# A change to a kernel

A Trainium2 kernel in raw Bass. Each change is traced through the code before it is run; then its result is given, and at the end why.

## The inputs

From the reference program:

~~~python
D_MODEL = 1024
BATCH = 1
SEQ = 1024
DEPTH = 2
N_MIXERS = 2
EXPAND = 2
D_INNER = EXPAND * D_MODEL
HEAD_SIZE = 64
N_HEADS = D_INNER // HEAD_SIZE
LORA_DECAY = 64
LORA_A = 64
LORA_V = 32
N_LERP = 6
CONV_WIDTH = 3
N_RWKV = (DEPTH + 1) // 2
N_CONV = DEPTH // 2
RMS_EPS = 1e-6
GN_EPS = 64e-5
L2_EPS = 1e-12
DEPTH_2 = 1
D_MIX = D_MODEL
ATT_HEADS = 8
ATT_HEAD_DIM = 64
ATT_WIDTH = ATT_HEADS * ATT_HEAD_DIM
KV_LATENT = 128
IDX_HEADS = 8
IDX_DIM = 32
TOPK_MAX = 256
Q_BLOCK = 128
SSM_WIDTH = D_MIX - ATT_WIDTH
GROUP_CH = 16
N_GROUPS = SSM_WIDTH // GROUP_CH
STATE = 64
DT_MIN = 0.001
DT_MAX = 0.1
LN_EPS = 1e-5
DEEPNORM_ALPHA = (2 * DEPTH_2) ** 0.25
DEEPNORM_BETA = (8 * DEPTH_2) ** -0.25
SPLITS = (ATT_WIDTH, KV_LATENT, IDX_HEADS * IDX_DIM, IDX_DIM, IDX_HEADS, ATT_WIDTH, SSM_WIDTH, SSM_WIDTH)
D_IN = sum(SPLITS)
_drawn_inputs = setup_inputs
def setup_inputs(seed=0):
    out = dict(first_inputs(seed))
    for name, value in second_inputs(seed + 1).items():
        if name != "x":
            out[name + "_2"] = value
    return out
def setup_inputs(seed=0):
    import zlib
    import numpy as np
    out = dict(_drawn_inputs(seed))
    spreads = {}
    factors = {'a_w1': 4.399,
     'a_w2': 4.371,
     'a_lnw': 4.951,
     'a_lnb': 4.961,
     'b_norm': 2.926,
     'final_norm': 2.872,
     'kv_norm_g_2': 8.0,
     'w_uk_2': 3.329,
     'w_uv_2': 2.762,
     'log_dt_2': 64.0,
     'a_re_2': 64.0,
     'a_im_2': 64.0,
     'b_re_2': 64.0,
     'b_im_2': 64.0,
     'c_re_2': 64.0,
     'c_im_2': 64.0,
     'b_glu_2': 64.0,
     'ln_b_2': 5.699}
    for name, (base, spread) in spreads.items():
        noise = np.random.default_rng([zlib.crc32(name.encode()), seed]).standard_normal(out[name].shape)
        drawn = base * np.exp(spread * noise) if base else spread * noise
        out[name] = __import__('jax').numpy.asarray(drawn.astype(out[name].dtype))
    for name, factor in factors.items():
        out[name] = (out[name] * factor).astype(out[name].dtype)
    return out
~~~

## The kernel

This version passes the check below. Parts that the changes do not touch are left out, as marked.

~~~python
import math
from contextlib import ExitStack
import concourse.bass as bass
from concourse import mybir
F32 = mybir.dt.float32
F32R = mybir.dt.float32r
ACT = mybir.ActivationFunctionType
ALU = mybir.AluOpType
P = 128
SEQ = 1024
D = 1024
DI = 2048
ND = D // P
NF = DI // P
HEAD = 64
HALF = 512
NHALF = SEQ // HALF
CH = 64
NCH = 4
PASS = NCH * CH
NPASS = HALF // PASS
CONV = 3
LORA = 64
RMS_EPS = 1e-6
GN_EPS = 64e-5
# ... lines 26 to 35 left out
        self.nc.all_engine_barrier()
def build_constants(nc, sb, block, s, scratch, base):
    k = dict(base)
# ... lines 39 to 45 stand in the diff
    def _(pool):
        count = [0]
        def step(ins):
            count[0] += 1
            ins.then_inc(s["const_step"], 1)
            pool.wait_ge(s["const_step"], count[0])
        def select(t, compare, base, pattern, mult, fill, blocks=None):
            v = t[:, :] if blocks is None else t[:, :].rearrange("p (a b) -> p a b", b=blocks)
            step(nc.gpsimd.affine_select(out=v, in_=v, compare_op=compare, fill=fill, base=base,
                                         pattern=pattern, channel_multiplier=mult))
        step(nc.gpsimd.memset(k["ident"][:, :], 0.0))
# ... lines 57 to 63 left out
        def by_head(name, src):
            for hd in range(2):
                r = slice(hd * HEAD, (hd + 1) * HEAD)
                step(nc.gpsimd.tensor_copy(k[name][r, :], src[r, r]))
# ... lines 68 to 70 left out
        step(nc.gpsimd.tensor_tensor(work[:, :], k["ident"][:, :], work[:, :], ALU.add))
# ... lines 72 to 76 left out
        step(nc.gpsimd.tensor_scalar(work[:, :], k["b16"][:, :], -1.0, 0.0, ALU.mult, ALU.add))
        select(work, ALU.is_ge, -1, [[1, P]], -1, 0.0)
        by_head("neg16u", work)
        step(nc.gpsimd.tensor_scalar(work[:, :], k["b16"][:, :], -1.0, 0.0, ALU.mult, ALU.add))
        select(work, ALU.is_ge, -1, [[-1, P]], 1, 0.0)
        by_head("neg16l", work)
        step(nc.gpsimd.tensor_tensor(work[:, :], k["b16"][:, :], k["b32"][:, :], ALU.subtract))
        select(work, ALU.is_ge, -1, [[-1, P]], 1, 0.0)
        by_head("neg32l", work)
        step(nc.gpsimd.tensor_tensor(work[:, :], k["b32"][:, :], k["b64"][:, :], ALU.subtract))
# ... lines 87 to 93 stand in the diff
def rwkv_block(nc, d, x1t, base):
    with ExitStack() as ctx:
        def sb(name, shape, dt=F32):
            return ctx.enter_context(nc.sbuf_tensor("a_" + name, shape, dt))
        s = Semaphores(nc, "a_")
        bank = [ctx.enter_context(nc.psum_tensor(f"a_bank{i}", [P, HALF], F32)) for i in range(8)]
# ... lines 100 to 109 left out
        yT = sb("yT", [P, NF, HALF])
        wt = sb("wt", [P, 4, ND, P])
        wo = [wt[:, 2 * i:2 * i + 2, :, :].rearrange("p a b c -> p (a b) c") for i in range(2)]
# ... lines 113 to 119 stand in the diff
            pair[i]["AR"] = sb(f"p{i}_AR", [P, NCH, 2, CH])
            pair[i]["pc"] = sb(f"p{i}_pc", [P, NVEC])
        trs = sb("trs", [P, 4, NCH, CH])
        tr = {n: trs[:, i, :, :] for i, n in enumerate("ABVK")}
        xtok = sb("xtok", [P, PASS // P, D])
        sc = {n: sb("sc_" + n, [P, NCH, CH]) for n in ("Arb", "Aak", "Ark", "M32", "M64")}
        iv1, iv2, pr12 = (sb(n, [P, 2, NCH, CH]) for n in ("iv_1", "iv_2", "pr_12"))
        iv = {"S1": iv1[:, 0, :, :], "E1": iv1[:, 1, :, :], "S2": iv2[:, 0, :, :], "E2": iv2[:, 1, :, :], "X": sb("iv_X", [P, NCH, CH])}
# ... lines 128 to 134 stand in the diff
        lwa1 = sb("lwa1", [P, ND, 2 * LORA])
        lwa1m = sb("lwa1m", [P, ND, 2 * LORA])
        ends = sb("ends", [P, 4, HALF])
        rows1 = ends[:, 0, 0:P]
        rows2 = ends[:, 0, P:2 * P]
        osb = [ends[:, i, :] for i in range(2)]
        resid = [ends[:, 2 + i, :] for i in range(2)]
        sqt = [t["y"], t["ysq"]]
        xx = [t["yn"], t["sg"]]
# ... lines 144 to 147 left out
        with nc.Block() as block:
            k = build_constants(nc, sb, block, s, [ends[:, 1, i * P:(i + 1) * P] for i in range(4)], base)
            @block.sync
            def _(sp):
                for i, n in enumerate(VEC):
                    src = d[n][0] if n != "a_rk" else d[n][0].rearrange("h n -> (h n)")
                    sp.dma_start(rows1[i * NF:(i + 1) * NF, :], src.rearrange("(r c) -> r c", c=P)).then_inc(s["rows"], 16)
                sp.dma_start(rows2[0:ND, :], d["a_norm"][0].rearrange("(r c) -> r c", c=P)).then_inc(s["rows"], 16)
                sp.dma_start(rows2[ND:7 * ND, :], d["a_mu"][0].rearrange("j (r c) -> (j r) c", c=P)).then_inc(s["rows"], 16)
# ... lines 157 to 159 left out
            def _(pe):
                pe.wait_ge(s["rows"], 16 * (len(VEC) + 2))
                pe.wait_ge(s["const"], 1)
                nv, nd = len(VEC) * NF, 7 * ND
                nc.tensor.transpose(bank[0][:, 0:nv], rows1[0:nv, :], k["ident"][0:nv, 0:nv]).then_inc(s["pg"], 1)
# ... lines 165 to 171 stand in the diff
                nc.vector.memset(S_all[:, :, :], 0.0)
                nc.vector.memset(lwa2[:, :, :], 0.0).then_inc(s["lwa2_zero"], 1)
                nc.vector.memset(S4[:, 0, :], 0.0).then_inc(s["prk"], 1)
                nc.vector.memset(S4[:, 1, :], 0.0).then_inc(s["pv"], 1)
                nc.vector.memset(S4[:, 2, :], 0.0).then_inc(s["bv"], 1)
                nc.vector.memset(S4[:, 3, :], 0.0).then_inc(s["xT"], 1)
                nc.vector.memset(S4[:, 4, :], 0.0).then_inc(s["bdR"], 1)
# ... lines 179 to 190 left out
            def _(act):
                act.wait_ge(s["const"], 1)
                nc.scalar.activation(t["y"][:, 0:1], k["ident"][:, 0:1], ACT.Copy).then_inc(s["bonus_out"], 1)
                nc.scalar.activation(t["ysq"][:, 0:1], k["ident"][:, 0:1], ACT.Copy).then_inc(s["resid"], 2)
        HEADS = [slice(i * HEAD, (i + 1) * HEAD) for i in range(2)]
# ... lines 196 to 208 left out
        with nc.Block() as block:
# ... lines 210 to 239 left out
            def _(pe):
                mm, ident = nc.tensor.matmul, k["ident"]
                def before(ps, h):
                    pe.wait_ge(s["xtok"], 16 * ps + 16)
                    pe.wait_ge(s["dve_pass"], ps + 1)
                    pe.wait_ge(s["osb"], h * ND + 2)
# ... lines 246 to 249 left out
                    for c in range(ND):
                        pe.wait_ge(s["sq"], ps * ND + c + 1)
                        mm(bank[0][:, 0:PASS], k["ones"][:, :], sqt[c % 2][:, :], start=(c == 0), stop=(c == ND - 1)).then_inc(s["sq_used"], 1)
                    m = ps * NF
                    pe.wait_ge(s["wk"], (m + 1) * 48)
                    for c in range(ND):
                        pe.wait_ge(s["xx"], ps * ND + c + 1)
                        h_c, first, last = hT[:, c, 1:PASS + 1], c == 0, c == ND - 1
                        mm(bank[3][:, 0:PASS], lwa1[:, c, :], h_c, start=first, stop=False)
                        mm(bank[3][:, 0:PASS], lwa1m[:, c, :], xx[c % 2][:, :], start=False, stop=last).then_inc(s["lwa_used"], 1)
# ... lines 260 to 263 left out
                def at_tiles():
                    pe.wait_ge(s["const"], 1)
                def columns_of(o, src, col):
                    for c in range(NCH):
                        for rows in HEADS:
                            r = mm(o[rows, c:c + 1], src[rows, c * CH:(c + 1) * CH], col[rows, 0:1], start=True, stop=True)
                    return r
                def rows_of(o, col):
                    for c in range(NCH):
                        for rows in HEADS:
                            r = mm(o[rows, c * CH:(c + 1) * CH], col[rows, c:c + 1].to_broadcast([HEAD, CH]), ident[rows, rows], start=True, stop=True)
                    return r
                def by_head(o, lhs, src):
                    for rows in HEADS:
                        r = mm(o[rows, :], lhs[rows, 0:HEAD], src[rows, :], start=True, stop=True)
                    return r
                def low_rank(m):
# ... lines 281 to 283 left out
                    mm(bank[0][:, PASS:], lwa2[:, 1, :], hwa[:, :], start=True, stop=True).then_inc(s["pwa"], 1)
# ... lines 285 to 299 left out
                def gate(m, lo, hi):
                    if lo == 0:
                        pe.wait_ge(s["wg"], (m + 1) * 16)
                        pe.wait_ge(s["gs"], m + 1)
# ... lines 304 to 306 left out
                def vals(m, lo, hi, bk=1):
                    if lo == 0:
                        pe.wait_ge(s["wv"], (m + 1) * 16)
                        if bk == 1:
                            pe.wait_ge(s["k2"], m + 1)
# ... lines 312 to 314 left out
                def key_norm(m):
                    there = pe.compute_val(m + 1)
                    at_tiles()
                    pe.wait_ge(s["ksq"], there)
                    columns_of(bank[6], t["ksq"], base["ones"]).then_inc(s["pss"], 1)
                def key_norm_out(m):
                    there = pe.compute_val(m + 1)
                    at_tiles()
                    pe.wait_ge(s["rn"], there)
                    rows_of(bank[6], col4["rinv"]).then_inc(s["prinv"], 1)
                def bonus_sum(m, e):
                    there = pe.compute_val(m + 1)
# ... lines 327 to 347 stand in the diff
                    gate(m, 0, ND)
                    receptance(m, 0, ND)
# ... lines 350 to 352 left out
                def step(n, par, p, q, m, p_before=None):
                    bdt, e2 = pair[par], pair[1 - par]
                    ready = pe.compute_val(n + 1)
                    def quad(bk, lhs, rhs, wide=CH, at=0):
                        for c in range(NCH):
# ... lines 358 to 367 stand in the diff
                            what(m, lo, hi)
                    A, R = bdt["AR"][:, :, 0, :], bdt["AR"][:, :, 1, :]
                    V = bdt["v"][:, :].rearrange("p (c n) -> p c n", n=CH)
                    AR = bdt["AR"][:, :, :, :].rearrange("p c w t -> p c (w t)")
                    two = pe.compute_val(n + 2)
                    at_tiles()
                    pe.wait_ge(s["bd"], two)
                    quad(3, bdt["B"], AR, 2 * CH).then_inc(s["N"], 1)
                    quad(4, A, bdt["B"]).then_inc(s["Mm"], 1)
                    two = pe.compute_val(n + 2)
                    at_tiles()
                    pe.wait_ge(s["bonus_out"], two)
                    quad(5, bdt["K"], AR, 2 * CH).then_inc(s["Aak"], 1)
                    chained = pe.compute_val(n * NCH + 1)
                    at_tiles()
                    pe.wait_ge(s["Sc"], chained)
# ... lines 384 to 391 stand in the diff
                    fill(keys, 0, 2)
                    at_tiles()
                    pe.wait_ge(s["S1E1"], ready)
# ... lines 395 to 402 stand in the diff
                    pe.wait_ge(s["Arb_out"], ready)
                    quad(3, iv["E2"], iv["X"]).then_inc(s["pX2"], 1)
                    at_tiles()
                    pe.wait_ge(s["trAB_out"], ready)
# ... lines 407 to 413 stand in the diff
                    pe.wait_ge(s["S4E4"], ready)
                    quad(2, iv["S1"], iv["E1"]).then_inc(s["pE8"], 1)
                    at_tiles()
# ... lines 417 to 419 left out
                    at_tiles()
# ... lines 421 to 425 left out
                    at_tiles()
                    pe.wait_ge(s["X8"], ready)
# ... lines 428 to 434 stand in the diff
                    merged = pe.compute_val(2 * n + 1)
                    at_tiles()
# ... lines 437 to 439 left out
                    at_tiles()
                    pe.wait_ge(s["X32"], ready)
                    quad(4, sc["M64"], iv["X"])
                    turn(4, iv["X"], PASS).then_inc(s["pZY"], 1)
                    at_tiles()
                    pe.wait_ge(s["trVK_out"], ready)
                    quad(7, sc["Aak"], tr["V"]).then_inc(s["pW0"], 1)
# ... lines 447 to 461 left out
                    quad(4, iv["X"], pr["W0"], at=PASS).then_inc(s["pP12"], 1)
                    fill(vals, 2, 5)
                    def heads(bk, at, c, lhs, rhs, start, stop):
                        for rows in HEADS:
                            r = mm(bank[bk][rows, at + c * CH:at + (c + 1) * CH], lhs[rows, c, :], rhs[rows, c, :], start=start, stop=stop)
                        return r
                    at_tiles()
                    pe.wait_ge(s["P12"], ready)
                    quad(3, pr["P1"], tr["B"]).then_inc(s["pG"], 1)
                    if m is not None:
                        unit = pe.compute_val(m + 2)
                        at_tiles()
                        pe.wait_ge(s["bd"], unit)
# ... lines 475 to 482 left out
                    quad(5, pr["P1"], sc["Arb"]).then_inc(s["pR"], 1)
                    fill(vals, 5, ND)
                    if m is not None:
                        gated = pe.compute_val(m + 2)
                        at_tiles()
                        pe.wait_ge(s["gs"], gated)
                    at_tiles()
                    pe.wait_ge(s["G"], ready)
                    for c in range(NCH):
                        if c:
                            states = pe.compute_val(n * NCH + c + 1)
# ... lines 494 to 510 stand in the diff
                            n = h * ND + j * 2 + i
                            pe.wait_ge(s["dve_pass"], (h + 1) * NPASS + 1)
                            pe.wait_ge(s[f"wo{i}"], 16 * (h * (ND // 2) + j) + 16)
                            pe.wait_ge(s["osb"], n + 1)
                            for c in range(NF):
                                mm(bank[i][:, :], wo[i][:, c, :], yT[:, c, :], start=(c == 0), stop=False)
                            pe.wait_ge(s["resid"], n + 3)
                            for b in range(HALF // P):
                                r = mm(bank[i][:, b * P:(b + 1) * P], resid[i][:, b * P:(b + 1) * P], ident[:, :], start=False, stop=(b == HALF // P - 1))
# ... lines 520 to 522 left out
            def _(act):
                a = nc.scalar.activation
                def before(ps, h):
                    act.wait_ge(s["dve_pass"], ps + 1)
                    for i in range(2):
                        act.wait_ge(s[f"x1t{i}"], 16 * (h * (ND // 2)) + 16)
                    for c in range(ND):
# ... lines 530 to 533 left out
                        a(sqt[c % 2][:, :], bank[c][:, 0:PASS], ACT.Square).then_inc(s["sq"], 1)
                    act.wait_ge(s["msq"], ps + 1)
                    a(t["var"][:, :], t["var"][:, :], ACT.Sqrt).then_inc(s["rms"], 1)
# ... lines 537 to 539 left out
                def rates(m, e):
                    act.wait_ge(s["pwa"], m + 1)
                    act.wait_ge(s["pc"], m + 1)
                    act.wait_ge(s["bd"], m + 1)
                    a(t["sg"][:, :], bank[0][:, 0:PASS], ACT.Tanh, bias=e["pc"][:, HW0:HW0 + 1], scale=0.5).then_inc(s["tw"], 1)
                    a(t["as"][:, :], bank[0][:, PASS:], ACT.Tanh, bias=e["pc"][:, HA0:HA0 + 1], scale=0.5).then_inc(s["ta"], 1)
                def decays(m, e):
# ... lines 547 to 549 left out
                    a(t["eN"][:, :], t["Ls"][:, :], ACT.Exp, scale=DECAY).then_inc(s["eLN"], 1)
                def keys(m, e):
                    act.wait_ge(s["pk"], m + 1)
                    a(t["ksq"][:, :], bank[1][:, 0:PASS], ACT.Square, scale=e["pc"][:, KK:KK + 1]).then_inc(s["ksq"], 1)
                    a(t["kk"][:, :], bank[1][:, 0:PASS], ACT.Copy, scale=e["pc"][:, KK:KK + 1]).then_inc(s["kr"], 1)
                def vals(m, e, bk=1):
                    act.wait_ge(s["pv"], m + 2)
                    act.wait_ge(s["bv"], m + 1)
                    a(e["v"][:, :], bank[bk][:, 0:PASS], ACT.Copy).then_inc(s["vcp"], 1)
                def bonus(m, e):
                    act.wait_ge(s["pbon"], m + 1)
                    a(e["bon"][:, :], bank[5][:, 0:PASS], ACT.Copy).then_inc(s["bonus_out"], 1)
                def gate(m, e):
                    act.wait_ge(s["pg"], m + 2)
                    act.wait_ge(s["tail"], m + 1)
                    a(e["gs"][:, :], bank[2][:, 0:PASS], ACT.Tanh, scale=0.5).then_inc(s["tg"], 1)
                def first(m, par, p, ps):
# ... lines 567 to 573 left out
                def step(n, par, p, q, m, p_before=None):
                    e = pair[1 - par]
                    def copy(tile, bk, done, scale=1.0):
# ... lines 577 to 592 stand in the diff
                    copy_two(iv2, 2, "S2E2")
                    act.wait_ge(s["pE4"], ready)
                    act.wait_ge(s["X1"], ready)
                    copy_two(iv1, 7, "S4E4")
                    if m is not None:
# ... lines 598 to 600 left out
                    if m is not None:
# ... lines 602 to 609 left out
                    copy(pr["W0"], 7, "W0c")
                    if m is not None:
                        bonus(m, e)
                        gate(m, e)
                    act.wait_ge(s["pP12"], ready)
                    copy_two(pr12, 4, "P12", scale=-1.0)
# ... lines 616 to 624 stand in the diff
                            n = h * ND + j * 2 + i
                            act.wait_ge(s["dve_pass"], (h + 1) * NPASS + 1)
                            act.wait_ge(s["xres"], 16 * h + 16)
                            act.wait_ge(s["pout"], n + 1)
                            a(resid[i].rearrange("p (b n) -> p b n", n=P), xres[:, :, bass.ds((j * 2 + i) * P, P)], ACT.Copy).then_inc(s["resid"], 1)
                        for i in range(2):
                            n = h * ND + j * 2 + i
                            act.wait_ge(s["osb"], n + 3)
                            nc.scalar.dma_start(x1t[bass.ds((j * 2 + i) * P, P), bass.ds(h * HALF, HALF)], osb[i]).then_inc(s[f"x1t{i}"], 16)
                loops(act, before, first, step, after)
# ... lines 635 to 637 left out
            def _(pool):
# ... lines 639 to 643 left out
                def before(ps, h):
                    for c in range(ND):
# ... lines 646 to 650 left out
                        if c:
                            pool.wait_ge(s["xx"], n)
                        else:
# ... lines 654 to 660 stand in the diff
                        root(n - 1)
                    if m is not None:
                        bonus(m, pair[1 - par])
                    else:
                        root(n)
                loops(pool, before, lambda m, par, p, ps: bonus(m, pair[par]), step, lambda h: None)
            @block.vector
            def _(v):
                tt, ts, stt = nc.vector.tensor_tensor, nc.vector.tensor_scalar, nc.vector.scalar_tensor_tensor
                def before(ps, h):
                    v.wait_ge(s["dve_pass"], ps + 1)
                    v.wait_ge(s["sq_used"], (ps + 1) * ND)
                    v.wait_ge(s["sq"], (ps + 1) * ND)
                    ts(t["var"][:, :], bank[0][:, 0:PASS], 1.0 / D, RMS_EPS, ALU.mult, ALU.add).then_inc(s["msq"], 1)
                    v.wait_ge(s["rms"], ps + 1)
                    nc.vector.reciprocal(t["var"][:, :], t["var"][:, :]).then_inc(s["rs"], 1)
# ... lines 677 to 695 left out
                def rates(m, e):
                    v.wait_ge(s["tw"], m + 1)
                    ts(t["sg"][:, :], t["sg"][:, :], 0.5, 0.5, ALU.mult, ALU.add).then_inc(s["sgw"], 1)
                    v.wait_ge(s["sgw"], m + 1)
                    nc.vector.tensor_tensor_scan(t["Ls"][:, :], k["chunk_keep"][:, :], t["sg"][:, :], 0.0, ALU.mult, ALU.add).then_inc(s["Ls"], 1)
                    v.wait_ge(s["ta"], m + 1)
                    ts(t["as"][:, :], t["as"][:, :], 0.5, 0.5, ALU.mult, ALU.add).then_inc(s["asig"], 1)
                    v.wait_ge(s["Ls"], m + 1)
                    tt(t["eLp"][:, :], t["Ls"][:, :], t["sg"][:, :], ALU.subtract).then_inc(s["Lp"], 1)
                    v.wait_ge(s["asig"], m + 1)
                    v.wait_ge(s["pc"], m + 1)
                    ts(t["k2"][:, :], t["as"][:, :], e["pc"][:, KA:KA + 1], e["pc"][:, OMKA:OMKA + 1], ALU.mult, ALU.add).then_inc(s["kf"], 1)
# ... lines 708 to 711 left out
                def keys(m, e):
                    v.wait_ge(s["kf"], m + 1)
                    v.wait_ge(s["kr"], m + 1)
                    tt(t["k2"][:, :], bank[1][:, 0:PASS], t["k2"][:, :], ALU.mult).then_inc(s["k2"], 1)
                    tt(t["as"][:, :], t["as"][:, :], t["kk"][:, :], ALU.mult).then_inc(s["ka"], 1)
# ... lines 717 to 719 left out
                    tt(t["as"][:, :], t["as"][:, :], t["eN"][:, :], ALU.mult).then_inc(s["kan"], 1)
                    v.wait_ge(s["k2"], m + 1)
                    by_chunk(e["K"], t["k2"], t["eN"])
                def bonus_keys(m, e):
                    v.wait_ge(s["prk"], m + 2)
                    stt(e["bon"][:, :], bank[0][:, 0:PASS], e["pc"][:, RK:RK + 1], t["k2"][:, :], ALU.mult, ALU.mult).then_inc(s["rkp"], 1)
                    side_by_side(e, 1, bank[0][:, 0:PASS], e["eL"]).then_inc(s["bdR"], 1)
                def clamp(m):
                    v.wait_ge(s["pss"], m + 1)
                    ts(col4["ss"][:, :], bank[6][:, 0:NCH], L2_EPS * L2_EPS, None, ALU.max).then_inc(s["ssm"], 1)
                    v.wait_ge(s["ssm"], m + 1)
                    nc.vector.reciprocal(col4["rinv"][:, :], col4["ss"][:, :]).then_inc(s["rn"], 1)
                def unit_keys(m, e):
                    v.wait_ge(s["prinv"], m + 1)
                    v.wait_ge(s["kan"], m + 1)
                    tt(e["B"][:, :, :].rearrange("p c n -> p (c n)"), bank[6][:, 0:PASS], t["as"][:, :], ALU.mult).then_inc(s["bd"], 1)
                def gate(m, e):
                    v.wait_ge(s["tg"], m + 1)
                    ts(e["gs"][:, :], e["gs"][:, :], 0.5, 0.5, ALU.mult, ALU.add).then_inc(s["sgg"], 1)
                    v.wait_ge(s["sgg"], m + 1)
                    tt(e["gs"][:, :], bank[2][:, 0:PASS], e["gs"][:, :], ALU.mult).then_inc(s["gs"], 1)
                def first(m, par, p, ps):
# ... lines 742 to 747 left out
                    unit_keys(m, e)
                    gate(m, e)
                def step(n, par, p, q, m, p_before=None):
# ... lines 751 to 765 stand in the diff
                        v.wait_ge(s["ybv"], n + 1)
                        v.wait_ge(s["gs"], n + 2)
                        o = yT[:, bass.ds(p, 1), bass.ds(q * PASS, PASS)].rearrange("p o n -> p (o n)")
                        tt(o, t["yn"][:, :], e["gs"][:, :], ALU.mult).then_inc(s["tail"], 1)
                    def four(bk):
                        return bank[bk][:, 0:PASS].rearrange("p (c n) -> p c n", n=CH)
                    def same(mask):
                        return k[mask][:, :].unsqueeze(1).to_broadcast([P, NCH, CH])
                    def masked(tile, bk, mask):
                        return tt(tile[:, :, :], four(bk), same(mask), ALU.mult)
# ... lines 776 to 780 left out
                    def masked_heads(tile, bk, w, mask):
                        src = bank[bk][:, :].rearrange("p (c w t) -> p c w t", c=NCH, w=2)
                        return tt(tile[:, :, :], src[:, :, w, :], same(mask), ALU.mult)
                    v.wait_ge(s["N"], ready)
# ... lines 785 to 790 stand in the diff
                    masked(sc["M32"], 4, "neg32l")
                    masked(sc["M64"], 4, "neg64l").then_inc(s["M64"], 1)
                    v.wait_ge(s["Aak"], ready)
# ... lines 794 to 800 stand in the diff
                    if m is not None:
                        rates(m, e2)
                    add_to_x("X4", "pX4", "X2")
                    if p_before is not None:
                        tail(n - 1, e2, p_before)
                    add_to_x("X8", "pX8", "X4")
                    if m is not None:
                        keys(m, e2)
                        bonus_keys(m, e2)
                    v.wait_ge(s["Sc"], n * NCH + 1)
                    v.wait_ge(s["py"], n + 1)
                    ts(S4[:, 0, :], S_all[:, bass.ds(p, 1), :].rearrange("p o n -> p (o n)"), 1.0, None, ALU.mult).then_inc(s["Sload"], 1)
# ... lines 813 to 823 left out
                    tt(pr["G"][:, :, :], same("diag"), four(3), ALU.add).then_inc(s["G"], 1)
                    v.wait_ge(s["pH"], ready)
                    tt(pr["H"][:, :, :], four(6), ends(), ALU.mult).then_inc(s["H"], 1)
                    v.wait_ge(s["pR"], ready)
                    tt(e["AR"][:, :, 1, :], e["AR"][:, :, 1, :], four(5), ALU.add).then_inc(s["R"], 1)
                    v.wait_ge(s["H"], ready)
                    for c in range(NCH):
                        v.wait_ge(s["pS"], n * NCH + c + 1)
                        stt(S4[:, c + 1, :], bank[7][:, c * CH:(c + 1) * CH], e["eL"][:, (c + 1) * CH - 1:(c + 1) * CH], pr["H"][:, c, :], ALU.mult, ALU.add).then_inc(s["Sc"], 1)
                    v.wait_ge(s["Sc"], (n + 1) * NCH + 1)
# ... lines 834 to 839 stand in the diff
                def after(h):
                    with v.Fori(0, ND // 2) as j:
                        for i in range(2):
# ... lines 843 to 845 left out
                            nc.vector.tensor_copy(osb[i], bank[i][:, :]).then_inc(s["osb"], 1)
                loops(v, before, first, step, after)
        s.give_back()
def conv_block(nc, d, x1t, xT, base):
    with ExitStack() as ctx:
        def sb(name, shape, dt=F32):
            return ctx.enter_context(nc.sbuf_tensor("b_" + name, shape, dt))
        s = Semaphores(nc, "b_")
        bank = [ctx.enter_context(nc.psum_tensor(f"b_bank{i}", [P, HALF], F32)) for i in range(6)]
# ... lines 855 to 867 left out
        rows = sb("rows", [P, P])
        cols = sb("cols", [P, 2 * ND + CONV * NF])
# ... lines 870 to 889 left out
        def norm_act(act, tag):
            for c in range(ND):
# ... lines 892 to 895 left out
                nc.scalar.activation(sq[c % 2][:, :], xT[:, c, :], ACT.Square).then_inc(s["sq" + tag], 1)
# ... lines 897 to 904 left out
        with nc.Block() as block:
            @block.sync
            def _(sp):
                for i, v in enumerate((d["b_norm"][0], d["final_norm"])):
                    sp.dma_start(rows[i * ND:(i + 1) * ND, :], v.rearrange("(r c) -> r c", c=P)).then_inc(s["rows"], 16)
                sp.dma_start(rows[2 * ND:nrow, :], d["b_conv"][0].rearrange("j (r c) -> (j r) c", c=P)).then_inc(s["rows"], 16)
# ... lines 911 to 925 left out
            def _(pe):
                pe.wait_ge(s["rows"], 48)
                nc.tensor.transpose(bank[0][:, 0:nrow], rows[0:nrow, :], base["ident"][0:nrow, 0:nrow]).then_inc(s["cols"], 1)
                for i in range(4):
                    nc.tensor.transpose(bank[4][:, 0:nrow], rows[0:nrow, :], base["ident"][0:nrow, 0:nrow]).then_inc(s[f"p{i}"], 1)
                nc.tensor.transpose(bank[4][:, 0:nrow], rows[0:nrow, :], base["ident"][0:nrow, 0:nrow]).then_inc(s["pout"], 2)
# ... lines 932 to 951 left out
            def _(act):
                norm_act(act, "1")
                def round_h(h, c):
                    act.wait_ge(s["ht"], h * ND + c + 1)
                    act.wait_ge(s["p3"], h * NF + 1)
                    nc.scalar.activation(hR[:, c, :], ht[c % 2][:, :], ACT.Copy).then_inc(s["hR"], 1)
                def round_weights(h, f, i):
# ... lines 959 to 961 left out
                    nc.scalar.activation(wR[:, i, :, :], w[:, i, :, :], ACT.Copy).then_inc(s[f"wR{i}"], 1)
                def chunk(h, f, more):
# ... lines 964 to 966 left out
                    nc.scalar.activation(c_sb[:, :], bank[0][:, :], ACT.Copy).then_inc(s["out0"], 1)
# ... lines 968 to 971 left out
                    nc.scalar.activation(acc[:, :], cu[:, 0:HALF], ACT.Copy, scale=tap[:, 0:1]).then_inc(s["tap0"], 1)
# ... lines 973 to 982 left out
                    nc.scalar.activation(yR[:, bass.ds(f, 1), :].rearrange("p o n -> p (o n)") if more else yR[:, f, :], y[:, :], ACT.Copy).then_inc(s["yR"], 1)
# ... lines 984 to 1013 left out
            def _(v):
# ... lines 1015 to 1023 left out
                def normed(h, c):
                    n = h * ND + c
                    if n >= 2:
                        v.wait_ge(s["hL"], n - 1)
                    stt(ht[c % 2][:, :], xT[:, c, tokens(h)], cols[:, c:c + 1], rs[:, tokens(h)], ALU.mult, ALU.mult).then_inc(s["ht"], 1)
# ... lines 1029 to 1101 left out
GRP, STATES, GCH = 32, 64, 16
# ... lines 1103 to 1107 left out
IH, IDIM = 8, 32
# ... lines 1109 to 1127 left out
def s5_block(nc, d, xT, base, mixed, latent, gate_a):
    w_in = d["w_in_2"][0].rearrange("(k q) n -> q k n", q=P)
    with ExitStack() as outer:
        y2 = outer.enter_context(nc.sbuf_tensor("s_y2", [P, SUB, SSM], F32))
        with ExitStack() as ctx:
            def sb(name, shape, dt=F32):
                return ctx.enter_context(nc.sbuf_tensor("s_" + name, shape, dt))
# ... lines 1135 to 1159 left out
            dg = sp1("dg", [GCH, GRP])
# ... lines 1161 to 1193 left out
                            m = nc.tensor.transpose(bank[2 + i][:, b * P:(b + 1) * P], t[:, b, :], base["ident"][:, :])
                        m.then_inc(s["cT"], 1)
                    pe.wait_ge(s["ldd"], 16)
                    nc.tensor.transpose(bank[4][0:GCH, 0:GRP], dr[:, :], base["ident"][0:GRP, 0:GRP]).then_inc(s["dT"], 1)
                    pe.wait_ge(s["pw"], 1)
                    for i in range(NK):
                        m = nc.tensor.transpose(wide[:, i * GRP:(i + 1) * GRP], pw[:, i, :], base["ident"][0:GRP, 0:GRP])
# ... lines 1201 to 1322 left out
                            m = nc.tensor.transpose(turned[:, g * P:(g + 1) * P], u4[:, g, :, :].rearrange("p i c -> p (i c)"), base["ident"][:, :])
# ... lines 1324 to 1326 left out
                            m = nc.tensor.transpose(turned_b[:, g * P:(g + 1) * P], stb[:, g, :, :].rearrange("p i c -> p (i c)"), base["ident"][:, :])
# ... lines 1328 to 1427 left out
        with ExitStack() as ctx:
            def sb(name, shape, dt=F32):
                return ctx.enter_context(nc.sbuf_tensor("g_" + name, shape, dt))
            s = Semaphores(nc, "g_")
            bank = [ctx.enter_context(nc.psum_tensor(f"g_bank{i}", [P, SEQ], F32)) for i in range(4)]
            NE = SSM // P
# ... lines 1434 to 1436 left out
            rows = sb("rows", [2 * NE, P])
# ... lines 1438 to 1441 left out
            sg = sb("sg", [P, SEQ])
# ... lines 1443 to 1458 left out
                    nc.tensor.transpose(bank[3][:, 0:2 * NE], rows[:, :], base["ident"][0:2 * NE, 0:2 * NE]).then_inc(s["bT"], 1)
# ... lines 1460 to 1464 left out
                            m = nc.tensor.transpose(bank[j % 2][:, e * P:(e + 1) * P], y2[:, j, e * P:(e + 1) * P], base["ident"][:, :])
# ... lines 1466 to 1534 left out
def attention_block(nc, d, xT, base, mixed, latent, gaT):
    with ExitStack() as ctx:
        def sb(name, shape, dt=F32):
            return ctx.enter_context(nc.sbuf_tensor("t_" + name, shape, dt))
# ... lines 1539 to 1550 left out
        with ExitStack() as sub:
# ... lines 1552 to 1557 left out
            sg = sb2("sg", [P, SEQ])
# ... lines 1559 to 1571 left out
                        m = nc.tensor.transpose(big[1][:, b * P:(b + 1) * P], latent[:, 3, b * P:(b + 1) * P], base["ident"][:, :])
# ... lines 1573 to 1575 left out
                        m = nc.tensor.transpose(po[1][:, h * P:(h + 1) * P], wuk[:, 2 * h:2 * h + 2, :].rearrange("p a b -> p (a b)"), base["ident"][:, :])
# ... lines 1577 to 1594 left out
                        m = nc.tensor.transpose(tp[:, b * P:(b + 1) * P], cT[:, b * P:(b + 1) * P], base["ident"][:, :])
# ... lines 1596 to 1630 left out
        with ExitStack() as sub:
# ... lines 1632 to 1650 left out
            with nc.Block() as block:
                @block.tensor
                def _(pe):
# ... lines 1654 to 1660 left out
                    def index(k):
                        b, h = divmod(k, IH)
                        pe.wait_ge(s["pT"], k + 1)
                        rows = slice((h % 4) * IDIM, (h % 4 + 1) * IDIM)
# ... lines 1665 to 1667 left out
                    def turn(k):
                        pe.wait_ge(s["exp"], k + 1)
                        if k:
                            pe.wait_ge(s["pT"], k)
                            pe.wait_ge(s["rl"], min(k, ISLOTS))
                        for j in range(k // AH + 1):
                            m = nc.tensor.transpose(tp[:, j * P:(j + 1) * P], sm[k % 2][:, j * P:(j + 1) * P], base["ident"][:, :])
                        m.then_inc(s["tr"], 1)
# ... lines 1676 to 1693 left out
                            m = nc.tensor.transpose(po[1][:, j * P:(j + 1) * P], att[:, j * P:(j + 1) * P], base["ident"][:, :])
# ... lines 1695 to 1780 left out
                def _(v):
# ... lines 1782 to 1797 left out
                    def choose(b, h):
                        sc = score[b % 2][:, 0:keys(b)]
# ... lines 1800 to 1833 left out
        def sb(name, shape, dt=F32):
            return ctx.enter_context(nc.sbuf_tensor("o_" + name, shape, dt))
        s = Semaphores(nc, "o_")
        bank = [ctx.enter_context(nc.psum_tensor(f"o_bank{i}", [P, D], F32)) for i in range(2)]
# ... lines 1838 to 1933 left out
~~~

## The check

Each version is built for the chip and then run in the instruction-level simulator with its race detector on. The run must end, and the outputs must be finite and agree with the reference within bounds. A version can fail by a data race, a semaphore race, a deadlock, NaN or inf, wrong values, a read of memory that it has not written, or a refusal by the build. The simulator fills memory that was never written with NaN and refuses most reads of bytes that still belong to an earlier tile. The race detector takes semaphore waits and drains, with what follows from them, as order. Queue order serves between TensorE's matmuls and transposes, except in the row-tile case below; on another engine it does not order a compute instruction's write after an earlier compute instruction's read, whatever the distance. It also counts as data races, when nothing orders them, two engines on one PSUM bank and 32-partition quadrant, reads included; two matmuls from different row tiles of one tiling mode into one bank and quadrant; and two Pool instructions in which different Q7 cores both read or both write the same 16 partitions, the cores being counted from each operand's start partition. A wait on an engine's compute instruction covers its earlier compute instructions. Most reads of SBUF or PSUM bytes last written under another tensor's name are refused, padding included.

## Change 1, to the kernel above

~~~diff
--- before.py
+++ after.py
@@ -39,7 +39,6 @@
     per_head = ("diag", "center", "upper_incl", "upper", "neg16u", "neg16l", "neg32l", "neg64l")
     k.update((n, sb("const_" + n, [P, CH], F32)) for n in per_head)
     k["minus_half"] = sb("const_minus_half", [P, 1], F32)
-    k["mean_col"] = sb("const_mean_col", [P, 1], F32)
     k.update((n, scratch[i]) for i, n in enumerate(("b16", "b32", "b64", "work")))
     k["chunk_keep"] = sb("const_chunk_keep", [P, PASS], F32)
     @block.gpsimd
@@ -87,7 +86,6 @@
         select(work, ALU.is_ge, -1, [[-1, P]], 1, 0.0)
         by_head("neg64l", work)
         step(nc.gpsimd.memset(k["minus_half"][:, :], -0.5))
-        step(nc.gpsimd.memset(k["mean_col"][:, :], 1.0 / HEAD))
         step(nc.gpsimd.memset(k["chunk_keep"][:, :], 1.0))
         nc.gpsimd.memset(k["chunk_keep"][:, 0:PASS:CH], 0.0).then_inc(s["const"], 1)
     return k
@@ -113,7 +111,7 @@
         lwa2 = sb("lwa2", [2 * LORA, 2, P])
         hwa = sb("hwa", [2 * LORA, PASS])
         w_rows, a_rows = slice(0, LORA), slice(LORA, 2 * LORA)
-        t = {n: sb("t_" + n, [P, PASS]) for n in ("sg", "Ls", "eN", "eLp", "as", "ksq", "kk", "k2", "y", "ysq", "var", "yn", "yc")}
+        t = {n: sb("t_" + n, [P, PASS]) for n in ("sg", "Ls", "eN", "eLp", "as", "ksq", "kk", "k2", "y", "ysq", "var", "yn")}
         pair = [{n: sb(f"p{i}_{n}", [P, PASS]) for n in ("eL", "v", "bon", "gs")} for i in range(2)]
         for i in range(2):
             pair[i].update((n, sb(f"p{i}_{n}", [P, NCH, CH])) for n in "BK")
@@ -128,7 +126,8 @@
         iv["Z"], iv["Y"] = iv["S1"], iv["E1"]
         pr = {n: sb("pr_" + n, [P, NCH, CH]) for n in ("W0", "G", "H")}
         pr["P1"], pr["P2"] = pr12[:, 0, :, :], pr12[:, 1, :, :]
-        col4 = {n: sb("c4_" + n, [P, NCH]) for n in ("var", "rstd", "ss", "rinv")}
+        col4 = {n: sb("c4_" + n, [P, NCH]) for n in ("sum", "var", "rstd", "ss", "rinv")}
+        dg = sb("dg", [P, NCH, CH])
         ln = sb("ln", [P, 2])
         S4 = sb("S4", [P, NCH + 1, CH])
         S_all = sb("S_all", [P, NF, CH])
@@ -165,7 +164,7 @@
                 nc.tensor.transpose(bank[1][:, 0:nd], rows2[0:nd, :], k["ident"][0:nd, 0:nd]).then_inc(s["pout"], 2)
             @block.vector
             def _(v):
-                first = [("x1t0", 16), ("x1t1", 16), ("osb", 2), ("bd", 1), ("gs", 1), ("Yout", 1), ("dve_pass", 1), ("tail", 2), ("Sc", 1), ("py", 1)]
+                first = [("x1t0", 16), ("x1t1", 16), ("osb", 2), ("bd", 1), ("gs", 1), ("Yout", 1), ("dve_pass", 1), ("tail", 2), ("Sc", 1), ("py", 1), ("prs", 1), ("var", 1)]
                 first = [(s[name], count) for name, count in first]
                 for i, (sem, count) in enumerate(first):
                     nc.vector.memset(iv["X"][:, 0, i:i + 1], 0.0).then_inc(sem, count)
@@ -327,21 +326,15 @@
                     at_tiles()
                     pe.wait_ge(s["rkp"], there)
                     by_head(bank[5][:, 0:PASS], base["ones"], e["bon"]).then_inc(s["pbon"], 1)
-                def center(n):
-                    there = pe.compute_val(n + 2)
-                    at_tiles()
-                    pe.wait_ge(s["Yout"], there)
-                    by_head(bank[6][:, 0:PASS], k["center"], t["y"]).then_inc(s["pyc"], 1)
-                def variance(n):
-                    there = pe.compute_val(n + 1)
-                    at_tiles()
-                    pe.wait_ge(s["ysq"], there)
-                    columns_of(bank[6], t["ysq"], k["mean_col"]).then_inc(s["pvar"], 1)
-                def deviation(n):
-                    there = pe.compute_val(n + 1)
-                    at_tiles()
-                    pe.wait_ge(s["rstd"], there)
-                    rows_of(bank[6][:, PASS:], col4["rstd"]).then_inc(s["prs"], 1)
+                def normed(n):
+                    there, copied = pe.compute_val(n + 1), pe.compute_val(n + 2)
+                    at_tiles()
+                    pe.wait_ge(s["diag"], there)
+                    pe.wait_ge(s["Yout"], copied)
+                    for c in range(NCH):
+                        for rows in HEADS:
+                            r = mm(bank[6][rows, c * CH:(c + 1) * CH], t["y"][rows, c * CH:(c + 1) * CH], dg[rows, c, :], start=True, stop=True)
+                    r.then_inc(s["prs"], 1)
                 def first(m, par, p, ps):
                     low_rank(m)
                     pe.wait_ge(s["xg"], ps * ND + ND)
@@ -358,10 +351,10 @@
                             for rows in HEADS:
                                 r = mm(bank[bk][rows, at + c * wide:at + (c + 1) * wide], lhs[rows, c, :], rhs[rows, c, :], start=True, stop=True)
                         return r
-                    def turn(bk, src, at=0):
+                    def turn(bk, src, at=0, by=k["diag"]):
                         for c in range(NCH):
                             for rows in HEADS:
-                                r = mm(bank[bk][rows, at + c * CH:at + (c + 1) * CH], src[rows, c, :], ident[rows, rows], start=True, stop=True)
+                                r = mm(bank[bk][rows, at + c * CH:at + (c + 1) * CH], src[rows, c, :], by[rows, :], start=True, stop=True)
                         return r
                     def fill(what, lo, hi):
                         if m is not None:
@@ -384,8 +377,6 @@
                     pe.wait_ge(s["vcp"], ready)
                     turn(7, A)
                     turn(7, bdt["B"], PASS).then_inc(s["trAB"], 1)
-                    if p_before is not None:
-                        center(n - 1)
                     if m is not None:
                         low_rank(m)
                         pe.wait_ge(s["vcp"], n + 1)
@@ -395,8 +386,6 @@
                     pe.wait_ge(s["Yout"], ready)
                     quad(2, iv["E1"], iv["S1"])
                     quad(2, iv["S1"], iv["E1"], at=PASS).then_inc(s["pE2"], 1)
-                    if p_before is not None:
-                        variance(n - 1)
                     fill(keys, 2, 6)
                     at_tiles()
                     pe.wait_ge(s["S2E2"], ready)
@@ -407,7 +396,7 @@
                     quad(7, iv["E2"], iv["S2"])
                     quad(7, iv["S2"], iv["E2"], at=PASS).then_inc(s["pE4"], 1)
                     if p_before is not None:
-                        deviation(n - 1)
+                        normed(n - 1)
                     fill(keys, 6, ND)
                     fill(receptance, 0, 2)
                     at_tiles()
@@ -428,7 +417,7 @@
                     pe.wait_ge(s["M64"], ready)
                     quad(4, sc["M32"], iv["X"])
                     turn(4, iv["X"], PASS).then_inc(s["pZY"], 1)
-                    turn(7, V)
+                    turn(7, V, by=k["center"])
                     turn(7, bdt["K"], PASS).then_inc(s["trVK"], 1)
                     if m is not None:
                         key_norm(m)
@@ -494,17 +483,15 @@
                             at_tiles()
                             pe.wait_ge(s["Sc"], states)
                         heads(7, 0, c, pr["G"], S4, True, True).then_inc(s["pS"], 1)
-                        heads(2, 0, c, tr["V"], sc["Ark"], True, False)
-                        heads(2, 0, c, pr["P2"], sc["Arb"], False, False)
+                        heads(2, 0, c, sc["Ark"], tr["V"], True, False)
+                        heads(2, 0, c, sc["Arb"], pr["P2"], False, False)
                         if c == 0:
                             at_tiles()
                             pe.wait_ge(s["R"], ready)
-                        o = heads(2, 0, c, S4, R, False, True)
+                        o = heads(2, 0, c, R, S4, False, True)
                     o.then_inc(s["py"], 1)
                     if m is None:
-                        center(n)
-                        variance(n)
-                        deviation(n)
+                        normed(n)
                 def after(h):
                     with pe.Fori(0, ND // 2) as j:
                         for i in range(2):
@@ -577,16 +564,9 @@
                         return a(tile[:, :, :].rearrange("p a b -> p (a b)"), bank[bk][:, 0:PASS], ACT.Copy, scale=scale).then_inc(s[done], 1)
                     def copy_two(tiles, bk, done, scale=1.0):
                         return a(tiles[:, :, :, :].rearrange("p w a b -> p (w a b)"), bank[bk][:, :], ACT.Copy, scale=scale).then_inc(s[done], 1)
-                    def squares(n):
-                        act.wait_ge(s["pyc"], n + 1)
-                        act.wait_ge(s["tail"], n + 2)
-                        a(t["yc"][:, :], bank[6][:, 0:PASS], ACT.Copy)
-                        a(t["ysq"][:, :], bank[6][:, 0:PASS], ACT.Square).then_inc(s["ysq"], 1)
                     ready = n + 1
                     act.wait_ge(s["trAB"], ready)
                     copy_two(trs[:, 0:2, :, :], 7, "trAB_out")
-                    if p_before is not None:
-                        squares(n - 1)
                     if m is not None:
                         rates(m, e)
                     act.wait_ge(s["pE2"], ready)
@@ -616,9 +596,13 @@
                     if m is not None:
                         vals(m, e)
                     act.wait_ge(s["py"], n + 2)
+                    act.wait_ge(s["prs"], n + 1)
+                    act.wait_ge(s["var"], n + 1)
+                    for c in range(NCH):
+                        cols = slice(c * CH, (c + 1) * CH)
+                        o = a(t["ysq"][:, cols], bank[2][:, cols], ACT.Square, accum_out=col4["sum"][:, c:c + 1])
+                    o.then_inc(s["ysq"], 1)
                     a(t["y"][:, :], bank[2][:, 0:PASS], ACT.Copy).then_inc(s["Yout"], 1)
-                    if m is None:
-                        squares(n)
                 def after(h):
                     with act.Fori(0, ND // 2) as j:
                         for i in range(2):
@@ -654,7 +638,7 @@
                             pool.wait_ge(s["bv"], ps * NF + 1)
                         nc.gpsimd.tensor_tensor(xx[c % 2][:, :], hT[:, c, 0:PASS], hT[:, c, 1:PASS + 1], ALU.subtract).then_inc(s["xx"], 1)
                 def root(n):
-                    pool.wait_ge(s["var"], n + 1)
+                    pool.wait_ge(s["var"], n + 2)
                     nc.gpsimd.tensor_tensor(col4["rstd"][:, :], col4["var"][:, :], k["minus_half"][:, :].to_broadcast([P, NCH]), ALU.pow).then_inc(s["rstd"], 1)
                 def step(n, par, p, q, m, p_before=None):
                     if p_before is not None:
@@ -751,15 +735,17 @@
                     ready = n + 1
                     e, e2 = pair[par], pair[1 - par]
                     def spread(n):
-                        v.wait_ge(s["pvar"], n + 1)
-                        ts(col4["var"][:, :], bank[6][:, 0:NCH], GN_EPS, None, ALU.add).then_inc(s["var"], 1)
+                        v.wait_ge(s["ysq"], n + 1)
+                        ts(col4["var"][:, :], col4["sum"][:, :], 1.0 / HEAD, GN_EPS, ALU.mult, ALU.add).then_inc(s["var"], 1)
+                    def scales(n):
+                        v.wait_ge(s["rstd"], n + 1)
+                        v.wait_ge(s["prs"], n + 1)
+                        tt(dg[:, :, :], same("diag"), col4["rstd"][:, :].unsqueeze(2).to_broadcast([P, NCH, CH]), ALU.mult).then_inc(s["diag"], 1)
                     def tail(n, e, p):
                         ts(ln[:, :], pcols[:, LNW:LNB + 1, bass.ds(p, 1)].rearrange("p a o -> p (a o)"), 1.0, None, ALU.mult).then_inc(s["ln"], 1)
-                        v.wait_ge(s["prs"], n + 1)
-                        tt(t["yn"][:, :], bank[6][:, PASS:], t["yc"][:, :], ALU.mult).then_inc(s["yn"], 1)
+                        v.wait_ge(s["prs"], n + 2)
                         v.wait_ge(s["ln"], n + 1)
-                        v.wait_ge(s["yn"], n + 1)
-                        ts(t["yn"][:, :], t["yn"][:, :], ln[:, 0:1], ln[:, 1:2], ALU.mult, ALU.add).then_inc(s["ynw"], 1)
+                        ts(t["yn"][:, :], bank[6][:, 0:PASS], ln[:, 0:1], ln[:, 1:2], ALU.mult, ALU.add).then_inc(s["ynw"], 1)
                         v.wait_ge(s["ynw"], n + 1)
                         v.wait_ge(s["bv"], n + 2)
                         tt(t["yn"][:, :], t["yn"][:, :], e["bon"][:, :], ALU.add).then_inc(s["ybv"], 1)
@@ -785,6 +771,8 @@
                     masked_heads(iv["S1"], 3, 0, "neg16u").then_inc(s["S1"], 1)
                     v.wait_ge(s["Mm"], ready)
                     masked(iv["E1"], 4, "neg16l").then_inc(s["S1E1"], 1)
+                    if p_before is not None:
+                        spread(n - 1)
                     v.wait_ge(s["S1"], ready)
                     tt(iv["X"][:, :, :], iv["S1"][:, :, :], same("diag"), ALU.add).then_inc(s["X1"], 1)
                     masked_heads(sc["Arb"], 3, 1, "upper_incl").then_inc(s["Arb_out"], 1)
@@ -794,7 +782,7 @@
                     masked_heads(sc["Aak"], 5, 0, "upper")
                     masked_heads(sc["Ark"], 5, 1, "upper_incl").then_inc(s["Ark_out"], 1)
                     if p_before is not None:
-                        spread(n - 1)
+                        scales(n - 1)
                     if m is not None:
                         columns(m, e2, p + 1)
                     add_to_x("X2", "pX2", "X1")
@@ -834,6 +822,7 @@
                     ts(S_all[:, bass.ds(p, 1), :].rearrange("p o n -> p (o n)"), S4[:, NCH, :], 1.0, None, ALU.mult).then_inc(s["Ssave"], 1)
                     if m is None:
                         spread(n)
+                        scales(n)
                         tail(n, e, p)
                         v.wait_ge(s["tail"], n + 3)
                         nc.vector.memset(t["sg"][:, 0:1], 0.0).then_inc(s["dve_pass"], 1)
~~~

### Trace

1. The hunks in order.
 - Constants: `mean_col` and its memset go.
 - `t["yc"]` (1024 bytes per partition) goes. `col4["sum"]` (16 bytes) and `dg` [128,4,64] (1024 bytes) arrive.
 - The initial counts gain `("prs", 1)` and `("var", 1)`, with memset columns 10 and 11 of `iv["X"]`.
 - PE: `center`, `variance`, `deviation` become `normed`, which writes bank 6 columns 0:256 and waits on `diag` and `Yout`. `turn` gets `by`, default `k["diag"]`, and V is turned by `k["center"]`. The three bank-2 `heads` products swap operands.
 - ScalarE: `squares` goes. Four Square instructions with `accum_out` precede the copy to `t["y"]`, behind waits on `prs` and `var`.
 - Pool: `root` waits for `var` at n+2.
 - VectorE: `spread` reads `col4["sum"]`, `scales` writes `dg`, and `tail` reads bank 6 columns 0:256. The calls move.

2. Algebra. A matmul gives lhsT.T @ rhs. `turn(7, V, by=k["center"])` gives V^T C, token by channel, with the channel mean removed (C was already the centering matrix of the old `center`). Everything that reaches y through `tr["V"]` is linear in it: W0, P2, H and the state. The state starts at zero, so it is centred throughout. The bonus uses `e["v"]`, which stays uncentred, as before.

3. Orientation. Old: V^T Ark is channel by token. New: `heads(2, 0, c, sc["Ark"], tr["V"], ...)` is token by channel. `Arb^T P2` and `R^T S4` agree with it, because S4 is key by value and R is key by token. Each chunk is 64 by 64, so shapes hold. Squaring 64 columns of chunk c sums over channels for each token. `normed` computes y^T dg, channel by token with column t scaled by rstd[t]. That is the layout that `tail` and `yT` want. `by[rows, :]` of `diag` is a 64 by 64 identity, equal to `ident[rows, rows]`.

4. Bank-2 groups. For each c, start is True once, then two accumulating matmuls follow into the same columns before the next c starts. The Trainium skill's PSUM page says a first matmul clears the bits of the whole bank in its quadrants. No earlier group is still open then, and the two heads write different quadrants. Closed.

5. Counts at n=0: `prs`=1, `var`=1, `Yout`=1, `diag`=0. ScalarE waits `prs`≥1 and `var`≥1, met, then raises `ysq` to 1 and `Yout` to 2. In step 1, `spread(0)` waits `ysq`≥1 and makes `var`=2. `root(0)` waits `var`≥2 and makes `rstd`=1. `scales(0)` waits `rstd`≥1 and `prs`≥1 and makes `diag`=1. `normed(0)` waits `diag`≥1 and `Yout`≥2 and makes `prs`=2. `tail(0)` waits `prs`≥2. The same holds for n=7 with 8, 9, 8, 8, 9. For the last step of a pass, n=15: `normed(14)` gives `prs`=16, ScalarE needs 16, then `spread(15)`, `root(15)`, `scales(15)`, `normed(15)` make `prs`=17. Step 16 of the next pass asks for 17. Closed.

6. Can the moved waits form a cycle? `spread(n-1)` waits on the end of ScalarE's step n-1, which waits on `py`, the end of PE's step n-1, whose states come from VectorE's step n-1. `scales(n-1)` waits on Pool, where `root(n-1)` is first in step n. PE's `normed(n-1)` sits after the pE4 products. Before `scales`, VectorE waits for N, Mm and Aak, all issued by PE earlier than `normed`. The last step's `scales(n)` precedes PE's final `normed(n)` and needs only `normed(n-1)`. No cycle appears.

7. Buffer reuse, new tiles.
 - `col4["sum"]`: ScalarE rewrites after `var`≥n+1, raised by its reader `spread(n-1)`.
 - `t["y"]`: rewritten after `prs`≥n+1, raised by its reader `normed(n-1)`.
 - `col4["var"]`: `spread(n)` follows `scales(n-1)`, which waited for `root(n-1)`.
 - `col4["rstd"]`: `root(n)` waits for `spread(n)`, which VectorE issues after `scales(n-1)`; the wait covers that earlier read.
 - `dg`: `scales(n)` waits `prs`≥n+1, so its reader is done. Every column is written before the first read.
 
8. Bank 6. The write by `normed(n-1)` comes after `diag`, a VectorE increment in step n, so it follows the H and `unit_keys` reads of step n-1. Could `key_norm(m)` overwrite bank 6 or collide while `tail(n-1)` reads? VectorE issues `add_to_x("X8", ...)` after `tail(n-1)`, and PE runs `pe.wait_ge(s["X8"], ready)` before key_norm. That wait covers the read. Within its steps ScalarE no longer touches bank 6.

9. The removed `act.wait_ge(s["tail"], n + 2)` also fed an order: `tail(n-1)` writes `t["yn"]`, which `tail(n-2)` read on the same engine, and queue order does not serve there. The new chain is `prs` from `normed(n-1)`, which waited on `diag` from `scales(n-1)`, issued after `tail(n-2)`. The wait on `diag` covers that read, and VectorE waits on `prs` before writing. Closed. The `ln` tile is rewritten after VectorE waited for `rstd`, which followed a `var` increment later than the earlier reads. Closed.

10. Other ScalarE writes that lost the `pyc` and `tail` waits. `rates` waits `bd`, covering the last reads of `sg` and `as`. `gate` waits `tail` itself. `bonus` waits `pbon`. The waits of `decays` are left out. The first step of a pass ran without `squares` before.

11. Bank 2 and the pass end. The next write, `quad(2, iv["E1"], iv["S1"])`, waits `Yout`≥ready, and `Yout` rides on the copy after all four squares. The final `tail(n)` precedes `dve_pass`, so reuse of `y`, `ysq` and `yn` as `sqt` and `xx` follows `normed`. From a pass's second step on, `ysq` is rewritten after `var`, whose raiser waited on the earlier writes.

12. Operands. `accum_out` is fp32 [128,1] in SBUF. The ScalarE pages describe an accumulator output that adds along the free dimension; whether this builder starts it afresh is not printed. `dg` inputs both start at partition 0, so no quadrant mismatch. The 12 memset columns fit in 64. Space changes by about 12 bytes plus padding, and the full total cannot be formed. The `Semaphores` class is left out; `diag` replaces three names.

13. No fault was found. The riskiest access is `tail` reading bank 6 columns 0:256 beside `key_norm`; the wait on `X8` closes it. The remaining doubt is the unseen accumulator start and unseen lines. The forecast is a pass.

Verdict before the run: it passes the check (chance of passing: 84 in 100).

### Result

The version passed the check. It also gave the right result on a Trainium2 chip.

## Why change 1 passed

A near version failed with a data race:

~~~text
RaceCondition: Single-core race (core 0)
READ(a_t_y) without proper synchronization with prior op WRITE(a_t_y) which is Activation instruction #405, but this READ is only synchronized with Activation instructions through #404.
Prior Instruction I-2523 : ACT Activation out=[dt.float32@a_t_y_set:[[256, 128], [1, 256]]] in=[dt.float32@a_bank2_set:[[512, 128], [1, 256]], 0, 1, 0] func=ActivationFunctionType.Copy  update:S[a_Yout]++1
[cut]
~~~

From that version to this one:

~~~diff
--- before.py
+++ after.py
@@ -328,7 +328,8 @@
                     by_head(bank[5][:, 0:PASS], base["ones"], e["bon"]).then_inc(s["pbon"], 1)
                 def normed(n):
-                    there = pe.compute_val(n + 1)
+                    there, copied = pe.compute_val(n + 1), pe.compute_val(n + 2)
                     at_tiles()
                     pe.wait_ge(s["diag"], there)
+                    pe.wait_ge(s["Yout"], copied)
                     for c in range(NCH):
                         for rows in HEADS:
~~~

The easiest place to break was the read of `t["y"]` by `normed`. ScalarE issues the four Squares, with `o.then_inc(s["ysq"], 1)` on the last, and only then the copy into `t["y"]` that raises `Yout`. The chain to `normed` runs `ysq`, `spread`, `var`, `root`, `rstd`, `scales`, `diag`. A wait on `diag` therefore covers ScalarE only through the last Square, not the copy after it. Inside a pass, `normed(n - 1)` also stands behind PE's own earlier `pe.wait_ge(s["Yout"], ready)`, which asks for the same count; only the `normed(n)` of a pass's last step has no such wait before it.

The near version's message shows this gap: the read of `a_t_y` is synchronized with Activation instructions "only" through #404, while the writer is #405, the Copy that updates `a_Yout`. That #404 is the last Square is likely; the message does not name it. The differing lines add `copied = pe.compute_val(n + 2)` and `pe.wait_ge(s["Yout"], copied)`. `Yout` starts at 1 and gains 1 per step, so n + 2 is reached only when step n's copy is done.

The deciding rule is the check's: a wait on an engine's compute instruction covers its earlier compute instructions, hence not a later one. The message agrees. Before the change, `center` read `t["y"]` behind its own `pe.wait_ge(s["Yout"], there)`, with the same count. The chip gave the right result for this version; no chip run of the near version is shown.

The trace in hindsight. Step 5 counted `Yout`≥2 for `normed(0)`, where PE's earlier wait on `Yout` in the same step already asks for 2. It gave no `Yout` count for `normed(15)`, the kind of call that needs the new wait, and it did not say why `diag` alone fails. Step 7 treated `t["y"]` only for its rewriting, and step 13 named bank 6 as riskiest instead.

Step 6 is false in "needs only `normed(n-1)`": the last `scales(n)` also waits `rstd`≥n+1, through `root(n)`, `spread(n)`, `ysq` and `py`. No cycle follows, since `py` precedes the final `normed(n)`.

Step 12 left the accumulator's start open; the simulator pass and the right result on the chip settle that it gave usable sums here. Step 11's "next write" of bank 2 holds only inside a pass. After a pass's last step, `first` runs `gate`, whose result is read from bank 2, before that quad; PE's wait on `Yout` in the last step's `normed(n)` already orders it after ScalarE's reads of bank 2 in that step. Steps 10 and 12 leaned on left-out lines, for `decays` and the `Semaphores` class.

To carry over. When a change makes one engine issue two results in a row, each with its own semaphore, check that a reader of the later result waits on that semaphore or on something else that covers it, such as a later compute instruction of that engine, and not only on a chain that began at the earlier one.
